# A change to a kernel

A Trainium2 kernel in raw Bass. Each change is traced through the code before it is run; then its result is given, and at the end why.

## The inputs

From the reference program:

~~~python
D_MODEL = 1024
BATCH = 1
SEQ = 512
DEPTH = 2
D_MIX = D_MODEL
D_LRU = D_MIX // 2
H_LRU = 8
LRU_BLK = D_LRU // H_LRU
CONV_W = 4
LRU_C = 8.0
D_NSA = D_MIX - D_LRU
HEAD_DIM = 64
N_HEADS = D_NSA // HEAD_DIM
N_KV = 2
GROUP = N_HEADS // N_KV
KV_W = N_KV * HEAD_DIM
CMP_LEN = 32
CMP_STRIDE = 16
CMP_HID = 256
SLC_BLK = 64
SLC_TOPK = 16
WINDOW = 512
WIN_QBLK = 128
SLC_QBLK = 64
ROPE_THETA = 10000.0
EPS = 1e-6
NEG = -1e30
FORCE_BONUS = 1e4
SCALE = HEAD_DIM ** -0.5
D_IN = 2 * D_LRU + 2 * D_NSA + 6 * KV_W + 3 * N_HEADS
kernel_name = 'hymba_griffin_nsa_hybrid'
F32 = jnp.float32
_drawn_inputs = setup_inputs
def setup_inputs(seed: int = 0) -> dict:
    key = jax.random.key(seed)
    ks = jax.random.split(key, 20)
    nrm = lambda k, shape, scale: jax.random.normal(k, shape, dtype=F32) * scale
    u = jax.random.uniform(ks[7], (DEPTH, D_LRU), dtype=F32, minval=0.9, maxval=0.999)
    a0 = u ** (1.0 / LRU_C)
    return {
        'x': nrm(ks[0], (BATCH, SEQ, D_MODEL), 1.0),
        'norm_g': 1.0 + nrm(ks[1], (DEPTH, D_MODEL), 0.02),
        'w_in': nrm(ks[2], (DEPTH, D_MODEL, D_IN), D_MODEL ** -0.5),
        'conv_w': nrm(ks[3], (DEPTH, CONV_W, D_LRU), CONV_W ** -0.5),
        'conv_b': nrm(ks[4], (DEPTH, D_LRU), 0.02),
        'lru_wa': nrm(ks[5], (DEPTH, H_LRU, LRU_BLK, LRU_BLK), LRU_BLK ** -0.5),
        'lru_ba': nrm(ks[6], (DEPTH, D_LRU), 0.02),
        'lru_wi': nrm(ks[8], (DEPTH, H_LRU, LRU_BLK, LRU_BLK), LRU_BLK ** -0.5),
        'lru_bi': nrm(ks[9], (DEPTH, D_LRU), 0.02),
        'lru_lambda': jnp.log(a0) - jnp.log1p(-a0),
        'cmp_pos_k': nrm(ks[10], (DEPTH, CMP_LEN, HEAD_DIM), 0.1),
        'cmp_pos_v': nrm(ks[11], (DEPTH, CMP_LEN, HEAD_DIM), 0.1),
        'cmp_k_w1': nrm(ks[12], (DEPTH, CMP_LEN * HEAD_DIM, CMP_HID), (CMP_LEN * HEAD_DIM) ** -0.5),
        'cmp_k_w2': nrm(ks[13], (DEPTH, CMP_HID, HEAD_DIM), CMP_HID ** -0.5),
        'cmp_v_w1': nrm(ks[14], (DEPTH, CMP_LEN * HEAD_DIM, CMP_HID), (CMP_LEN * HEAD_DIM) ** -0.5),
        'cmp_v_w2': nrm(ks[15], (DEPTH, CMP_HID, HEAD_DIM), CMP_HID ** -0.5),
        'w_out': nrm(ks[16], (DEPTH, D_MIX, D_MODEL), D_MIX ** -0.5),
        'final_g': 1.0 + nrm(ks[17], (D_MODEL,), 0.02),
    }
def setup_inputs(seed=0):
    import zlib
    import numpy as np
    out = dict(_drawn_inputs(seed))
    spreads = {}
    factors = {'norm_g': 4.944,
     'lru_ba': 8.0,
     'lru_bi': 8.0,
     'cmp_pos_k': 8.0,
     'cmp_pos_v': 3.366,
     'final_g': 2.875}
    for name, (base, spread) in spreads.items():
        noise = np.random.default_rng([zlib.crc32(name.encode()), seed]).standard_normal(out[name].shape)
        drawn = base * np.exp(spread * noise) if base else spread * noise
        out[name] = __import__('jax').numpy.asarray(drawn.astype(out[name].dtype))
    for name, factor in factors.items():
        out[name] = (out[name] * factor).astype(out[name].dtype)
    return out
~~~

## The kernel

This version passes the check below. Parts that the changes do not touch are left out, as marked.

~~~python
from contextlib import ExitStack
import numpy as np
import concourse.bass as bass
from concourse import mybir
F32, F32R, BF16 = mybir.dt.float32, mybir.dt.float32r, mybir.dt.bfloat16
ALU, ACT, AX = mybir.AluOpType, mybir.ActivationFunctionType, mybir.AxisListType
P = 128
D_MODEL, SEQ, DEPTH = 1024, 512, 2
D_LRU = D_NSA = 512
LRU_BLK, CONV_W = 64, 4
HD, N_KV, GROUP = 64, 2, 4
CMP_LEN, CMP_STRIDE, CMP_HID = 32, 16, 256
EPS, BIG = 1e-6, 1e30
KT = D_MODEL // P
TT = SEQ // P
CT = D_LRU // P
NC = SEQ // CMP_STRIDE - CMP_LEN // CMP_STRIDE + 1
NPAIR = CMP_LEN // 2
NBLK = N_KV * NC
NCOL = NBLK + 2
HT = CMP_HID // P
COL_U, COL_GL, COL_Q, COL_GN = 0, 512, 1024, 1536
COL_KC, COL_VC, COL_KS, COL_VS, COL_KW, COL_VW, COL_GATE = 2048, 2176, 2304, 2432, 2560, 2688, 2816
N_GATE, GATE_COLS = 24, 32
PG, PFG, PCW, PCB, PBA, PBI, PLAM, NPAR = 0, 16, 24, 56, 64, 72, 80, 88
N_STAGE, N_RING, N_SLOT, N_E, N_SWP = 4, 3, 4, 6, 2
N_PAIR_COL = 2 * P
N_START = KT
PIECES = ((8, 8) + (4,) * 8 + (2, 0), (8, 8, 8) + (4,) * 9)
COEFS_AT = {1: ((0, 0), (0, 1)), 3: ((1, 0), (1, 1)), 5: ((2, 0),), 7: ((2, 1),), 9: ((3, 0),), 11: ((3, 1),)}
GATED_AT = {6: 0, 8: 1, 10: 2}
X_ON_ACT, N_WARM, N_IDLE = (1, 2, 4, 6), 10, 6
HALF = KT * P // 2
FIRST, SECOND, LAST = "kc", "vc", "vw"
GROUPS = [(0, 0), (0, 1), (0, 2), (1, 2), (1, 0), (1, 1), (2, 0), (2, 2), (2, 1), (3, 2), (3, 0), (3, 1)]
def group_order(i):
    return [group for group in GROUPS if group[0] == i]
def group_end(key):
    if key[0] == "C":
        return (key[1], 2) if key[2] == 1 else None
    return key[1:3] if key[3:] == (1, key[1]) else None
def probs_before(i, b, pair):
    if i == 0:
        return []
    if i == 1 or (i, b) == (2, 0):
        return [(i - 1, 0, pair), (i - 1, 1, pair)]
    return [(i, 0, pair)] if b else [(i - 1, 1, pair)]
def score_steps():
    steps = []
    for i in range(TT):
        heads = [(pair, r) for pair in range(2) for r in range(2)]
        if i < 2:
            n = 2 - i
            steps += [(i, (0, 1), tuple(heads[at:at + n])) for at in range(0, 4, n)]
        else:
            steps += [(i, (b,), (head,)) for b in range(2) for head in heads]
    return steps
def parts(step):
    return [(b, *head) for head in step[2] for b in step[1]]
def exp_parts(step, n):
    if len(step[1]) == 1:
        return [(0, n)]
    return [(at, g) for at, part in enumerate(parts(step)) if part[0] == n for g in range(N_KV)]
def tile_sets():
    def unit(i, b, pair):
        return [("P", i, b, pair, k) for k in (i, *range(i))]
    sets = [[*unit(0, 0, 0), *unit(0, 1, 0), *unit(0, 0, 1), *unit(0, 1, 1)], [("C", 0), ("C", 1)]]
    sets += [[*unit(1, 1, pair), *unit(1, 0, pair)] for pair in range(2)]
    sets += [[*unit(2, b, pair), *[("C", 2 + b)] * pair] for b in range(2) for pair in range(2)]
    return sets + [unit(3, b, pair) for b in range(2) for pair in range(2)]
SETS = tile_sets()
FAR = {tiles[0] for tiles in SETS[2:-1]}
UNIT_SET = {key[1:4]: n for n, tiles in enumerate(SETS) for key in tiles if key[0] == "P"}
def attention(l):
    pieces = [("F", ("Z", l, f"gn{r}"), p) for r in range(4) for p in range(KT)]
# ... lines 76 to 79 left out
    s, taken, closing, splits, tanhs, silus, finals = [], 0, [], 0, [], [], []
    def add(*some):
        s.extend((st[0], l, *st[1:]) for st in some)
    def fill(n):
        nonlocal taken, splits
        for st in pieces[taken:taken + n]:
            s.append(st)
            if st[0] == "G":
                if st[4] == CT - 1:
                    closing.append(("GE", *st[2:4]))
            elif st[2] == KT - 1 and st[1][0] == "Z":
                closing.append(("FE", st[1][2]))
                splits += 1
            elif st[1][0] == "OL" and st[2] % CT == CT - 1:
                closing.append(("OLE", 2 * st[1][2] + st[2] // CT))
                splits += st[2] == KT - 1
                splits += st[1:] == (("OL", DEPTH - 1, KT // 2 - 1), KT - 1)
        taken += n
    def close():
        for st in closing:
            add(st)
            if st[0] == "FE":
                tanhs.append(("TANH", st[1]))
                silus.append(("SG", st[1]))
            if st[0] == "GE" and st[2] == 1:
                add(("FMEAN", st[1]))
                finals.append(("FSCALE", st[1]))
        closing.clear()
    def split(kind):
        for _ in range(splits):
            add((kind,))
    def exps(step, half):
        return ("EX", step, half)
    def ended(n):
        last = {}
        for at, tiles in enumerate(SETS):
            for key in tiles:
                last[(key[1], 2) if key[0] == "C" else key[1:3]] = at + 1
        return [group for group in GROUPS if last[group] == n]
    fill(2)
    add(("TURN", LAST), ("TURNE", LAST))
    fill(N_START - 2)
    close()
    split("HI")
    add(*tanhs, ("CS2",), *silus)
    split("LO")
    splits = 0
    tanhs, silus, late = [], [], None
    for n, tiles in enumerate(SETS, 1):
        before = PIECES[l][n - 1]
        turns = [("T", key) for key in tiles if key not in FAR]
        gaps = max(1, len(turns) - 1)
        share = [before * (gaps - at) // gaps - before * (gaps - at - 1) // gaps for at in range(gaps)] + [0]
        for at, turn in enumerate(turns):
            add(turn)
            if at == 0:
                if late:
                    add(late)
                if n == len(SETS) - 1:
                    add(*(("K", *group) for group in COEFS_AT[n]), *(("KR", *group) for group in COEFS_AT[n]))
                add(*(("O", *group) for group in ended(n - 1)))
                if n == 1:
                    add(*(("K", *group) for group in COEFS_AT[n]), *(("KR", *group) for group in COEFS_AT[n]))
            if at == min(1, len(turns) - 1):
                add(*tanhs)
                if n < len(SETS) and SETS[n][0] in FAR:
                    add(("D", SETS[n][0]))
                if 1 < n < len(SETS) - 1:
                    add(*(("K", *group) for group in COEFS_AT.get(n, ())), *(("KR", *group) for group in COEFS_AT.get(n, ())))
                add(*silus)
                tanhs, silus = [], []
                if n in GATED_AT:
                    add(("Y", GATED_AT[n]), ("YH", "n", GATED_AT[n]))
            fill(share[at])
        split("HI")
        lows, splits = splits, 0
        if n in GATED_AT:
            add(("YL", "n", GATED_AT[n]))
        late = None
        if steps:
            a, b = steps.pop(0), steps.pop(0)
            add(("S", a), ("MX", a, 0), ("MX", a, 1))
            close()
            add(("S", b), ("MX", b, 0), ("MX", b, 1), exps(a, 0), exps(a, 1), exps(b, 0))
            late = exps(b, 1)
        else:
            close()
        add(*(("W", key) for key in tiles))
        if n < len(SETS) and SETS[n][0] in FAR:
            add(("DX", SETS[n][0]))
        add(*(("LO",) for _ in range(lows)))
    i = TT - 1
    add(*(("O", *group) for group in ended(len(SETS))), ("Y", i), ("YH", "n", i), ("YL", "n", i))
    while taken < len(pieces):
        fill(CT if taken % CT == 0 else CT - taken % CT)
        split("HI")
        lows, splits = splits, 0
        close()
        add(*(("LO",) for _ in range(lows)))
        if len(finals) > 1:
            add(finals.pop(0))
    add(*finals)
    return s
def schedule():
    s = []
    for l in range(DEPTH):
        def z(name, early=()):
            if early:
                s.extend([("ZP", l, name, 0, KT // 2), *((st[0], l, *st[1:]) for st in early), ("ZP", l, name, KT // 2, KT)])
            else:
                s.append(("ZP", l, name, 0, KT))
            s.extend([("Z", l, name), ("HI", l)])
        def c1(kv, *parts):
            s.extend(("C1", l, kv, part) for part in parts)
        def add(*steps):
            s.extend((st[0], l, *st[1:]) for st in steps)
# ... lines 196 to 259 left out
def stem(name):
    return name.rstrip("0123")
def ends_chunk(st):
    return st[0] in ("Z", "ON") or (st[0] == "F" and st[2] == KT - 1)
def chunk_of(st):
    return st[1] if st[0] == "F" else st
class Plan:
    def __init__(self, sched):
        self.split = []
# ... lines 269 to 284 left out
            elif k == "S" and st[2] == score_steps()[1]:
# ... lines 286 to 312 left out
        for at, st in enumerate(sched):
# ... lines 314 to 339 left out
        self.exps, self.exps_of, count = [], {}, 0
# ... lines 341 to 350 left out
        self.turn_no = {key: n for n, key in enumerate(self.turns)}
        self.turn_bank, self.bank_turns = [], []
        for key in self.turns:
            place = [tiles.index(key[1:]) - (tiles[0] in FAR) for tiles in SETS[-2:] if key[1:] in tiles]
            self.turn_bank.append(place[0] if place else 0)
            earlier = [n for n, bank in enumerate(self.turn_bank[:-1]) if bank == self.turn_bank[-1]]
            self.bank_turns.append(earlier[-1] if earlier else -1)
        self.near_no = dict(self.turn_no)
        self.far = [(st[1], *st[2]) for st in sched if st[0] == "D"]
        self.far_no = {key: n for n, key in enumerate(self.far)}
        self.weighed = [(st[1], *st[2]) for st in sched if st[0] == "W"]
        self.weigh_no = {key: n for n, key in enumerate(self.weighed)}
        places = {tile: n for tiles in SETS for n, tile in enumerate(tiles)}
        self.place = [places[key[1:]] for key in self.weighed]
        self.group_span = {}
        for n, key in enumerate(self.weighed):
            group = (key[0], key[2], 2) if key[1] == "C" else (key[0], *key[2:4])
            self.group_span[group] = (self.group_span.get(group, (n,))[0], n)
        self.groups = [st[1:] for st in sched if st[0] == "O"]
        self.group_no = {key: n for n, key in enumerate(self.groups)}
        self.coefs = [st[1:] for st in sched if st[0] == "K"]
        self.coef_no = {key: n for n, key in enumerate(self.coefs)}
        self.silus = {key: n for n, key in enumerate(st[1:] for st in sched if st[0] == "SG")}
        self.staged_at, count = {}, [0] * N_STAGE
        for n, key in enumerate(self.loads):
            count[n % N_STAGE] += 16 * self.pieces(key)
            self.staged_at[key] = count[n % N_STAGE]
    @staticmethod
    def pieces(key):
        if key[0] in ("ON", "OT"):
            return 2
        return 2 if key[0] == "Z" and stem(key[2]) in ("q", "gn") else 1
    @staticmethod
    def z_keys(key):
        return [key] if key[0] == "Z" else [(key[0], key[1], 2 * key[2] + mm) for mm in range(2)]
    @staticmethod
    def use(uses, key, who, banks, bank=None):
        def last(bank):
            return max((n for n, u in enumerate(uses) if u[2] == bank), default=-1)
        if bank is None:
            bank = min(range(banks), key=last)
        uses.append((key, who, bank, last(bank)))
    def freed(self, uses, n):
        who = uses[n][1]
        return who, sum(u[1] == who for u in uses[:n + 1])
def hybrid_trunk(nc, x, norm_g, w_in, conv_w, conv_b, lru_wa, lru_ba, lru_wi, lru_bi, lru_lambda,
# ... lines 397 to 404 left out
    with ctx:
        def sb(name, shape, dt=F32):
            return ctx.enter_context(nc.sbuf_tensor(name, shape, dt))
        def sem(name):
            return ctx.enter_context(nc.semaphore(name))
        def psum(name, n):
            return [ctx.enter_context(nc.psum_tensor(f"{name}{k}", [P, SEQ], F32)) for k in range(n)]
# ... lines 412 to 425 left out
        E = sb("E", [P, N_E, SEQ])
        swp = sb("swp", [P, N_SWP, SEQ])
# ... lines 428 to 434 left out
        hb, hid = sb("hb", [P, HT, NCOL]), sb("hid", [P, HT, NBLK])
# ... lines 436 to 442 left out
        soft = sb("soft", [P, 5, 8])
        nsp, psp = sb("nsp", [P, 8]), sb("psp", [P, 8])
        hba, hbi = sb("hba", [P, 8]), sb("hbi", [P, 8])
        ms, mhalf, rt = sb("ms", [P, TT]), sb("mhalf", [P, TT]), sb("rt", [P, TT])
        x_sq, table = sb("x_sq", [P, TT]), sb("table", [P, 1])
        par_row, pos_row = E[:, 0, 0:P], E[:, 0, P:2 * P]
        flat = cmpb[:, :].rearrange("p (j c) -> p j c", c=NCOL)
        sc = cmpb[:, 0:TT * 8 * NC].rearrange("p (i h c) -> p i h c", i=TT, c=NC)
        fin_sq, fin_ms, fin_rt = sb("fin_sq", [P, TT, 2]), sb("fin_ms", [P, TT]), sb("fin_rt", [P, TT])
        x_tok = probs[:, :, :].rearrange("p (t a) n -> p t (a n)", t=TT)
        dump = [E[:, 2:4, :], E[:, 4:6, :], silu_g[:, 0:2, :], silu_g[:, 2:4, :]]
        sq_tmp, sq_acc, spread_c = swp[:, 0, :], upad[:, CONV_W - 1:], [upad[:, CONV_W - 1:], probsT[:, N_SLOT, :]]
        coef_t, coef_rows = sb("coef_t", [P, 2, 32]), nc.dram_tensor("coef_rows", (2, 32, P), F32).ap()
        diag = probs[:, 0, :]
        UC, A = [probs[:, 0, :], probs[:, 1, :]], [probs[:, 2, :], probs[:, 3, :]]
        M, IU = [probs[:, 4, :], probs[:, 5, :]], [probs[:, 6, :], probs[:, 7, :]]
        THR, THI, TH, SQ = (probsT[:, n, :] for n in range(4))
        yn_hi, yn_lo = q_st[:, 0:GROUP, :], q_st[:, GROUP:2 * GROUP, :]
        z_ps, s_ps, t_ps = psum("z_ps", 2), psum("s_ps", 2), psum("t_ps", 2)
        (o_ps,), (a_ps,) = psum("o_ps", 1), psum("a_ps", 1)
        x_banks = [*t_ps, *s_ps, o_ps]
        o_banks, z_banks, aux_banks = [o_ps, a_ps], [*z_ps, o_ps], [a_ps, s_ps[1]]
        score_banks, turn_banks = [s_ps, [z_ps[1], t_ps[1]]], [t_ps[0], *s_ps, t_ps[1]]
        x_in = [sem(f"x_in{c}") for c in range(TT)]
        norm_in, par_in, tab_in, small_in = sem("norm_in"), sem("par_in"), sem("tab_in"), sem("small_in")
# ... lines 468 to 478 left out
        consts, lam_ok, exp_lam, lru_par = sem("consts"), sem("lam_ok"), sem("exp_lam"), sem("lru_par")
        x_new, h_hi_ok, h_lo_ok = sem("x_new"), sem("h_hi_ok"), sem("h_lo_ok")
        squared, sq_added, root_ok, diag_ok = sem("squared"), sem("sq_added"), sem("root_ok"), sem("diag_ok")
        gate_tanh, silu_ok = sem("gate_tanh"), sem("silu_ok")
        conv_ok, a_ok, th_ok, sq_ok, m_ok, root_m = sem("conv_ok"), sem("a_ok"), sem("th_ok"), sem("sq_ok"), sem("m_ok"), sem("root_m")
        ylru_ok, ylru_hi, ylru_lo = sem("ylru_ok"), sem("ylru_hi"), sem("ylru_lo")
        flat_ok, flat_act, hid_in, hid_tanh, hid_ok = sem("flat_ok"), sem("flat_act"), sem("hid_in"), sem("hid_tanh"), sem("hid_ok")
        rot_ok, rope_hi, rope_lo, swapped = sem("rot_ok"), sem("rope_hi"), sem("rope_lo"), [sem(f"swapped{k}") for k in range(N_SWP)]
        cs_sub, cs_exp, cs_ok = sem("cs_sub"), sem("cs_exp"), sem("cs_ok")
        min_ok, exp_ok, coef_ok, o_done = sem("min_ok"), sem("exp_ok"), sem("coef_ok"), sem("o_done")
        coef_out, spread_in = [sem(f"coef_out{k}") for k in range(2)], [sem(f"spread_in{k}") for k in range(2)]
        pt_act, pv_done = sem("pt_act"), sem("pv_done")
        blocks_ok, landed = sem("blocks_ok"), sem("landed")
        ynsa_ok, ynsa_hi, ynsa_lo = sem("ynsa_ok"), sem("ynsa_hi"), sem("ynsa_lo")
        fin_g, fin_squared, fin_read, fin_mean, fin_root = (sem("fin_g"), sem("fin_squared"), sem("fin_read"), sem("fin_mean"),
                                                            sem("fin_root"))
        fin_act, fin_dve = sem("fin_act"), sem("fin_dve")
        z_free, a_free = {"dve": z_dve, "out": x_new, "fin": fin_read}, {"dve": a_dve, "act": a_act}
        N_CONST = 10
        def wait_x(eng, m):
            by_act = m in X_ON_ACT
            eng.wait_ge(x_copied_act if by_act else x_copied, sum((k in X_ON_ACT) == by_act for k in range(m + 1)))
        def wait_z(eng, key):
            before = plan.z[z_no[key]][3]
            if before >= 0:
                who, count = plan.freed(plan.z, before)
                eng.wait_ge(z_free[who], count)
        def wait_aux(eng, key):
            before = plan.aux[aux_no[key]][3]
            if before >= 0:
                who, count = plan.freed(plan.aux, before)
                eng.wait_ge(a_free[who], count)
        def z_bank(key):
            return z_banks[plan.z[z_no[key]][2]]
        def aux_bank(key):
            return aux_banks[plan.aux[aux_no[key]][2]]
        def e_slot(key):
            return E[:, e_no[key] % N_E, :]
        def stage_of(key):
            return stage[:, load_no[key] % N_STAGE, :]
        def gate_part(key):
            return stage_of(key)[:, 0:KT * GATE_COLS].rearrange("p (k n) -> p k n", k=KT)
        def hi_count(n):
            return sum(key[2] != "gate" for key in plan.split[:n + 1])
        def split_into(n):
            key, slot = plan.split[n], n % N_RING
            if key[0] == "OT":
                return [h[:, 2 * key[2]:2 * key[2] + 2, :].rearrange("p a n -> p (a n)") for h in (h_hi, h_lo)]
            return [w_hi[:, slot, :], w_lo[:, slot, :]]
        def fin_half(t, c):
            return xT[:, c * CT:(c + 1) * CT, t * P:(t + 1) * P]
        def out_half(t, c):
            return out[0][t * P:(t + 1) * P, c * SEQ:(c + 1) * SEQ].rearrange("p (m j) -> p m j", j=P)
        def per_layer(things, l):
            return len(things) // DEPTH * l
        def wait_low(eng, n):
            eng.wait_ge(lo_dve, n + 1)
            if n < 2:
                eng.wait_ge(lo_pool, n + 1)
        def prob_cols(i, b):
            return b * (i + 1) * P if i < 2 else 0
        def wait_turned(eng, key):
            eng.wait_ge(pt_act, near_no[key] + 1)
        def wait_landed(eng, f):
            eng.wait_ge(landed, 64 * (f + 1))
        def slot_of(key):
            return probsT[:, plan.place[weigh_no[key]], :]
        def wait_slot(eng, key):
            n = weigh_no[key]
            before = [m for m in range(n) if plan.place[m] == plan.place[n]]
            if before:
                eng.wait_ge(pv_done, before[-1] + 1)
        def turn_bank(n):
            return turn_banks[plan.turn_bank[n]]
        def wait_turn_bank(eng, n):
            old = plan.bank_turns[n]
            if plan.turn_bank[n]:
                eng.wait_ge(exp_ok, plan.exps[per_layer(plan.steps, plan.turns[n][0] + 1) - (plan.turn_bank[n] < 3)])
            if old >= 0:
                wait_turned(eng, plan.turns[old])
        def scored(m, g):
            return score_banks[m % 2][g]
        def o_bank(l, i, b):
            return o_banks[group_no[(l, i, b)] % 2]
        def flat_in(eng, l, kv, g):
            name, c = ("kc", "vc")[kv], 2 * l + kv
            eng.wait_ge(z_dve, plan.freed(plan.z, z_no[("Z", l, name)])[1])
            if c >= 1:
                eng.wait_ge(a_full, aux_no[("C1", (c - 1) // 2, (c - 1) % 2)] + 1)
            if kv == 0 and l >= 1:
                eng.wait_ge(t_full, per_layer(plan.turns, l))
            tokens = e_slot((l, name))[g * HD:(g + 1) * HD, :].rearrange("p (c j h) -> p h j c", j=NPAIR // 2, h=2)
            for h in range(2):
# ... lines 572 to 577 left out
            return ins
        def x_part(eng, c):
            cols = slice(c * 2 * P, (c + 1) * 2 * P)
            eng.dma_start(x_tok[:, :, cols], x[0].rearrange("(t p) n -> p t n", p=P)[:, :, cols]).then_inc(x_in[c], 16)
        def chunk_done(n):
            return z_no[plan.z_keys(plan.split[n])[-1]] + 1
        block = ctx.enter_context(nc.Block())
        @block.sync
        def _(sync):
            def load(n):
                key = plan.loads[n]
                if n >= N_STAGE:
                    old = plan.loads[n - N_STAGE]
                    if old[0] == "C1":
                        if old[3] == 3:
                            sync.wait_ge(a_full, aux_no[old[:3]] + 1)
                        else:
                            sync.wait_ge(cmp_used, 3 * (2 * old[1] + old[2]) + old[3] + 1)
                    else:
                        sync.wait_ge(hi_split, hi_count(split_no[old]))
                        wait_low(sync, split_no[old])
                slot, done = stage_of(key), staged[n % N_STAGE]
                if key[0] == "C1":
                    _, l, kv, c = key
                    w = (cmp_k_w1, cmp_v_w1)[kv][l]
                    sync.dma_start(slot.rearrange("p (j n) -> p j n", j=4),
                                   w[c * 4 * P:(c + 1) * 4 * P, :].rearrange("(j p) n -> p j n", p=P)).then_inc(done, 16)
                    return
                if key[0] == "OT":
                    _, l, r = key
                    for g in range(N_KV):
                        at = D_LRU + (g * GROUP + r) * HD
                        sync.dma_start(slot[g * HD:(g + 1) * HD, :], w_out[l][at:at + HD, :]).then_inc(done, 16)
                    return
                dst = slot.rearrange("p (k n) -> p k n", k=KT)
                if key[0] in ("OL", "ON"):
                    _, l, j = key
                    dst2 = slot.rearrange("p (k n) -> p k n", k=CT)
                    cols = w_out[l][:, j * 2 * P:(j + 1) * 2 * P]
                    if key[0] == "OL":
                        sync.dma_start(dst2, cols[0:D_LRU, :].rearrange("(k p) n -> p k n", p=P)).then_inc(done, 16)
                        return
                    for g in range(N_KV):
                        sync.dma_start(dst2[g * HD:(g + 1) * HD, :, :],
                                       cols[D_LRU + g * GROUP * HD:D_LRU + (g + 1) * GROUP * HD, :]
                                       .rearrange("(r d) n -> d r n", d=HD)).then_inc(done, 16)
                    return
                _, l, name = key
                w = w_in[l].rearrange("(k p) n -> p k n", p=P)
                if stem(name) in ("q", "gn"):
                    at = (COL_Q if stem(name) == "q" else COL_GN) + int(name[-1]) * HD
                    for g in range(N_KV):
                        src = w[:, :, at + g * GROUP * HD:at + g * GROUP * HD + HD]
                        sync.dma_start(dst[:, :, g * HD:(g + 1) * HD], src).then_inc(done, 16)
                elif name == "gate":
                    sync.dma_start(gate_part(key),
                                   w[:, :, COL_GATE + N_GATE - GATE_COLS:COL_GATE + N_GATE]).then_inc(done, 16)
                else:
                    at = {"u": COL_U, "gl": COL_GL, "kc": COL_KC, "vc": COL_VC, "ks": COL_KS, "vs": COL_VS,
                          "kw": COL_KW, "vw": COL_VW}[stem(name)]
                    at += int(name[-1]) * P if name[-1].isdigit() else 0
                    sync.dma_start(dst, w[:, :, at:at + P]).then_inc(done, 16)
# ... lines 640 to 678 left out
            for at, st in enumerate(sched):
                kind = st[0]
                if st == ("CS2", DEPTH - 1):
                    sync.wait_ge(rot_ok, len(plan.rope))
                    for c, tab in enumerate((cosT, sinT)):
                        sync.dma_start(tab[:, :], final_g[c * SEQ:(c + 1) * SEQ].partition_broadcast(P)).then_inc(fin_g, 16)
                elif kind == "FSCALE":
                    t = st[2]
                    for c, done in enumerate((fin_act, fin_dve)):
                        if t < TT - 1 or c == 1:
                            sync.wait_ge(done, t + 1)
                            sync.dma_start(out_half(t, c), fin_half(t, c)).then_inc(stored, 16)
                elif kind == "DX":
                    key = (st[1], *st[2])
                    f = far_no[key]
                    sync.wait_ge(blocks_ok, f + 1)
                    wait_slot(sync, key)
                    for a in range(4):
                        sync.dma_start(slot_of(key)[:, a * P:(a + 1) * P],
                                       swp[32 * a:32 * a + 32, f % N_SWP, :].rearrange("b (c n) -> b c n", c=4)).then_inc(landed, 16)
                while n < len(plan.loads) and plan.load_at[n] <= at:
                    load(n)
                    if plan.loads[n][0] == "OL" and plan.loads[n][2] == 0 and plan.loads[n][1] + 1 < DEPTH:
                        small_weights(plan.loads[n][1] + 1)
                    n += 1
            sync.wait_ge(stored, 16 * 2 * TT)
        @block.gpsimd
        def _(pool):
            links = [0]
            def link(ins):
                links[0] += 1
                ins.then_inc(pool_link, 1)
                pool.wait_ge(pool_link, links[0])
# ... lines 712 to 748 left out
            def add_square(tag, m):
                n = tag * KT + m
                pool.wait_ge(squared, n + 1)
                if m == 0:
                    pool.tensor_copy(sq_acc, sq_tmp).then_inc(sq_added, 1)
                else:
                    pool.wait_ge(sq_added, n)
                    pool.tensor_tensor(sq_acc, sq_acc, sq_tmp, ALU.add).then_inc(sq_added, 1)
            def root(tag):
                if tag < 0:
                    pool.wait_ge(x_mean, 1)
                else:
                    pool.wait_ge(a_dve, plan.freed(plan.aux, aux_no[("ss", tag)])[1])
                pool.tensor_tensor(rt[:, :], ms[:, :], mhalf[:, :], ALU.pow).then_inc(root_ok, 1)
# ... lines 763 to 767 left out
            for st in sched:
# ... lines 769 to 774 left out
                elif kind == "SWAP":
# ... lines 776 to 778 left out
                    if n >= N_SWP:
                        pool.wait_ge(rot_ok, n - N_SWP + 1)
                    if name == "ks" and l >= 1:
                        pool.wait_ge(sq_added, KT * l)
                    for a in range(4):
                        pool.dma_start(swp[32 * a:32 * a + 32, n % N_SWP, :],
                                       e_slot((l, name))[32 * (a ^ 1):32 * (a ^ 1) + 32, :]).then_inc(swapped[n % N_SWP], 16)
                elif kind == "K":
                    _, l, i, b = st
                    n = plan.coef_no[(l, i, b)]
                    pool.wait_ge(coef_ok, n + 1)
                    if n >= 2:
                        pool.wait_ge(spread_in[b], 32 * (n // 2))
                    pool.dma_start(coef_rows[b].rearrange("h (a q) -> a h q", a=4), coef_t[:, b, :]).then_inc(coef_out[b], 16)
                elif kind == "KR":
                    _, l, i, b = st
# ... lines 795 to 802 left out
                    for g in range(N_KV):
                        pool.dma_start(spread_c[b][g * HD:(g + 1) * HD, :].rearrange("p (r q) -> p r q", r=GROUP),
                                       coef_rows[b][0:8, :].rearrange("(r g) q -> g r q", g=N_KV)[g].partition_broadcast(HD)).then_inc(spread_in[b], 16)
                elif kind == "FMEAN":
                    t = st[2]
# ... lines 808 to 810 left out
        def _(act):
            def split_hi(n):
                key = plan.split[n]
                if key[2] == "gate":
                    return
                act.wait_ge(staged[load_no[key] % N_STAGE], plan.staged_at[key])
                if key[0] == "OT":
                    act.wait_ge(z_full, z_no[("Z", key[1], f"gn{GROUP - 1}")] + 1)
                elif n >= N_RING:
                    act.wait_ge(z_full, chunk_done(n - N_RING))
                act.activation(split_into(n)[0], stage_of(key), ACT.Copy).then_inc(hi_split, 1)
            def norm_tile(tag, m):
                n = tag * KT + m
                if tag + 1 < DEPTH:
                    col = PG + KT + n
                    act.activation(h_hi[:, m, :], xT[:, m, :], ACT.Copy, scale=par[:, col:col + 1]).then_inc(h_hi_ok, 1)
                if n >= 1:
                    act.wait_ge(sq_added, n)
                act.activation(sq_tmp, xT[:, m, :], ACT.Square).then_inc(squared, 1)
            def rstd_in(tag):
                act.wait_ge(a_full, aux_no[("rb", tag)] + 1)
                act.activation(rstd[:, :], aux_bank(("rb", tag))[:, :], ACT.Copy).then_inc(a_act, 1)
            def evicted(l, name):
                act.wait_ge(z_dve, plan.freed(plan.z, z_no[("Z", l, name)])[1])
# ... lines 835 to 840 left out
            def x_squares(t):
                act.activation(dump[t].rearrange("p a n -> p (a n)"), x_tok[:, t, :], ACT.Square,
                               accum_out=x_sq[:, t:t + 1]).then_inc(x_squared, 1)
            def x_hi(m):
                act.wait_ge(x_turned, m + 1)
                act.activation(h_hi[:, m, :], x_banks[m % 5][:, :], ACT.Copy, scale=par[:, PG + m:PG + m + 1]).then_inc(h_hi_ok, 1)
            def x_copy(m):
                act.wait_ge(h_lo_ok, m + 1)
                act.activation(xT[:, m, :], x_banks[m % 5][:, :], ACT.Copy).then_inc(x_copied_act, 1)
            def half_hi(n, half, done):
                cols = slice(half * HALF, (half + 1) * HALF)
                act.activation(w_hi[:, n, cols], stage[:, n, cols], ACT.Copy).then_inc(done, 1)
# ... lines 853 to 875 left out
            for st in sched:
# ... lines 877 to 936 left out
                elif kind == "SILUT":
                    c = 2 * st[1] + st[2]
                    act.wait_ge(hid_in, c + 1)
                    act.activation(hid[:, :, :], hb[:, :, 0:NBLK], ACT.Tanh, scale=0.5).then_inc(hid_tanh, 1)
                elif kind == "RHI":
                    _, l, name = st
# ... lines 943 to 1011 left out
        def _(dve):
            links = [0]
            def link(ins):
                links[0] += 1
                ins.then_inc(dve_link, 1)
                dve.wait_ge(dve_link, links[0])
            def square_mean(t):
                dve.wait_ge(fin_squared, 2 * t + 2)
                dve.scalar_tensor_tensor(out=fin_ms[:, t:t + 1], in0=fin_sq[:, t, 0:1], scalar=EPS, in1=fin_sq[:, t, 1:2],
                                         op0=ALU.add, op1=ALU.add).then_inc(fin_mean, 1)
            def h_low(tag, m):
                n = (tag + 1) * KT + m
                dve.wait_ge(h_hi_ok, n + 1)
                dve.scalar_tensor_tensor(out=h_lo[:, m, :], in0=xT[:, m, :], scalar=par[:, PG + n:PG + n + 1],
                                         in1=h_hi[:, m, :].bitcast(F32), op0=ALU.mult, op1=ALU.subtract).then_inc(h_lo_ok, 1)
            def split_lo(n):
                key = plan.split[n]
                if key[2] == "gate":
                    dve.wait_ge(staged[load_no[key] % N_STAGE], plan.staged_at[key])
                    if key[1] >= 1:
                        dve.wait_ge(z_full, z_no[("Z", key[1] - 1, "gate")] + 1)
# ... lines 1033 to 1039 left out
            def mean_square(tag):
                dve.wait_ge(a_full, aux_no[("ss", tag)] + 1)
                dve.tensor_scalar(ms[:, :], aux_bank(("ss", tag))[:, 0:TT], 1.0 / D_MODEL, EPS, ALU.mult, ALU.add).then_inc(a_dve, 1)
            def diagonal(tag):
                dve.wait_ge(root_ok, tag + 2)
                for t in range(TT):
                    ins = dve.tensor_scalar(diag[:, t * P:(t + 1) * P], ident[:, :], rt[:, t:t + 1], None, ALU.mult)
                ins.then_inc(diag_ok, 1)
            def wait_e(key):
# ... lines 1049 to 1059 left out
                elif stem(name) in ("gl", "gn"):
                    dve.wait_ge(silu_ok, plan.silus[(l, name)] + 1)
                elif stem(name) == "y":
                    dve.wait_ge(ynsa_lo, TT * l + int(name[-1]) + 1)
# ... lines 1064 to 1083 left out
            def lambda_in():
                dve.wait_ge(a_dve, 3)
                dve.tensor_scalar(hba[:, :], par[:, PBA:PBA + 8], 0.5, None, ALU.mult)
                dve.tensor_scalar(hbi[:, :], par[:, PBI:PBI + 8], 0.5, None, ALU.mult)
                link(dve.tensor_scalar(LG, lam, -1.0, None, ALU.mult))
                dve.tensor_tensor(soft[:, 1, :], lam, LG, ALU.max).then_inc(lam_ok, 1)
# ... lines 1090 to 1105 left out
            def x_copy(m):
                dve.wait_ge(x_turned, m + 1)
                dve.tensor_copy(xT[:, m, :], x_banks[m % 5][:, :]).then_inc(x_copied, 1)
# ... lines 1109 to 1111 left out
            def split_lo_half(n):
                hi, lo = split_into(n)
                dve.tensor_tensor(lo[:, 0:HALF], stage_of(plan.split[n])[:, 0:HALF], hi[:, 0:HALF].bitcast(F32), ALU.subtract).then_inc(lo_dve, 1)
            def x_low(m):
                dve.wait_ge(h_hi_ok, m + 1)
                dve.scalar_tensor_tensor(out=h_lo[:, m, :], in0=x_banks[m % 5][:, :], scalar=par[:, PG + m:PG + m + 1],
                                         in1=h_hi[:, m, :].bitcast(F32), op0=ALU.mult, op1=ALU.subtract).then_inc(h_lo_ok, 1)
# ... lines 1119 to 1143 left out
            def spread(v):
                return v[:, :, :].rearrange("p i (h a) -> p (i h) a", a=1).to_broadcast([P, TT * 8, NC])
            for st in sched:
# ... lines 1147 to 1163 left out
                if kind == "SG":
                    _, l, name = st
                    sg = silu_g[:, int(name[-1]), :]
                    dve.wait_ge(gate_tanh, plan.silus[(l, name)] + 1)
                    dve.scalar_tensor_tensor(out=sg, in0=sg, scalar=1.0, in1=e_slot((l, name)),
                                             op0=ALU.add, op1=ALU.mult).then_inc(silu_ok, 1)
# ... lines 1170 to 1179 left out
                    def tap(j):
                        c = PCW + (CONV_W * l + j) * CT + t
                        return upad[:, j:j + SEQ], par[:, c:c + 1]
# ... lines 1183 to 1197 left out
                elif kind == "SCAN":
# ... lines 1199 to 1202 left out
                    link(dve.tensor_tensor_scan(UC[t % 2], A[t % 2], IU[t % 2], 0.0, ALU.mult, ALU.add))
                    dve.wait_ge(silu_ok, plan.silus[(l, f"gl{t}")] + 1)
                    dve.scalar_tensor_tensor(out=UC[t % 2], in0=UC[t % 2], scalar=0.5, in1=silu_g[:, t, :],
                                             op0=ALU.mult, op1=ALU.mult).then_inc(ylru_ok, 1)
# ... lines 1207 to 1221 left out
                elif kind == "SILU1":
                    _, l, kv = st
                    key = ("C1T", l, kv)
                    dve.wait_ge(a_full, aux_no[key] + 1)
                    dve.tensor_copy(hb[:, :, :], aux_bank(key)[:, 0:HT * NCOL].rearrange("p (m c) -> p m c", m=HT)).then_inc(a_dve, 1)
                    dve.wait_ge(a_dve, plan.freed(plan.aux, aux_no[key])[1])
                    for m in range(HT):
# ... lines 1229 to 1235 left out
                elif kind == "HIDE":
# ... lines 1237 to 1240 left out
                    if kv == 0:
                        dve.tensor_scalar(kc_bd[0:HD, 0:NC], bank[0:HD, 0:NC], 0.5, None, ALU.mult)
                        dve.tensor_scalar(kc_bd[HD:P, NC:2 * NC], bank[HD:P, NC:2 * NC], 0.5, None, ALU.mult).then_inc(a_dve, 1)
                    else:
                        dve.tensor_scalar(vc_sb[0:NBLK, 0, :], bank[0:NBLK, 0:HD], half_of[0:NBLK, 0:1], None, ALU.mult)
                        dve.tensor_scalar(vc_sb[0:NBLK, 1, :], bank[0:NBLK, 0:HD], half_of[0:NBLK, 1:2], None, ALU.mult).then_inc(a_dve, 1)
                elif kind == "CMPE":
                    _, l, name = st
# ... lines 1249 to 1254 left out
                elif kind == "ROPE":
# ... lines 1256 to 1259 left out
                    dve.wait_ge(tab_in, 16 * 5)
                    dve.wait_ge(swapped[n % N_SWP], 64 * (n // N_SWP + 1))
                    turned = swp[:, n % N_SWP, :]
                    dve.tensor_tensor(turned, turned, sinT[:, :], ALU.mult)
# ... lines 1264 to 1294 left out
                elif kind == "MX":
                    _, l, step, g = st
                    m, many, W = step_no[(l, *step)], len(parts(step)), P * (step[0] + 1)
                    if g == 0 and m >= 2:
                        dve.wait_ge(exp_ok, plan.exps[m - 1])
                    dve.wait_ge(s_full, N_KV * m + g + 1)
                    dve.tensor_reduce(mn[:, m % 2, g, 0:many], scored(m, g)[:, 0:many * W].rearrange("p (h w) -> p h w", h=many),
                                      AX.X, ALU.min).then_inc(min_ok, 1)
                elif kind == "D":
# ... lines 1304 to 1307 left out
                    if f >= N_SWP:
                        wait_landed(dve, f - N_SWP)
                    dve.transpose(swp[:, f % N_SWP, :].rearrange("p (c h a) -> p c h a", c=4, h=4),
                                  probs[:, 4 * pair:4 * pair + 4, c0:c0 + P].rearrange("p h (b c) -> p c h b", c=4)).then_inc(blocks_ok, 1)
                elif kind == "K":
                    _, l, i, b = st
# ... lines 1314 to 1322 left out
                    link(dve.tensor_tensor(c8, c8, gate, ALU.mult))
                    dve.transpose(coef_t[:, n % 2, :], coef[:, :]).then_inc(coef_ok, 1)
                elif kind == "O":
                    _, l, i, b = st
# ... lines 1327 to 1344 left out
                elif kind == "Y":
                    _, l, i = st
                    e = e_slot((l, f"y{i}")).rearrange("p (r q) -> p r q", r=GROUP)
                    dve.wait_ge(silu_ok, plan.silus[(l, "gn3")] + 1)
                    dve.wait_ge(o_done, group_no[(l, *group_order(i)[-1])] + 1)
                    dve.scalar_tensor_tensor(out=e, in0=e, scalar=0.5, in1=silu_g[:, :, i * P:(i + 1) * P],
# ... lines 1351 to 1373 left out
                elif kind == "FSCALE":
                    t = st[2]
                    dve.wait_ge(fin_root, t + 1)
                    dve.wait_ge(fin_read, 2 * t + 2)
                    dve.tensor_scalar(fin_half(t, 1), fin_half(t, 1), fin_rt[:, t:t + 1], None, ALU.mult).then_inc(fin_dve, 1)
        @block.tensor
        def _(pe):
# ... lines 1381 to 1415 left out
            def gate_chunk(key):
                n = split_no[key]
                bank = z_bank(key)
                wait_low(pe, n)
                wait_z(pe, key)
                for step in range(KT // 4):
                    for j in range(4):
                        k = 4 * step + j
                        ins = pe.matmul(bank[j * GATE_COLS:(j + 1) * GATE_COLS, :], gate_w[:, k, :], xT[:, k, :],
                                        start=(step == 0), stop=(step == KT // 4 - 1), skip_group_check=True)
                ins.then_inc(z_full, 1)
# ... lines 1427 to 1445 left out
            def sum_squares(tag):
                wait_aux(pe, ("ss", tag))
                pe.wait_ge(o_done, per_layer(plan.groups, tag + 1))
                pe.wait_ge(exp_ok, plan.exps[per_layer(plan.steps, tag + 1)])
                pe.wait_ge(sq_added, KT * (tag + 1))
                for t in range(TT):
                    ins = pe.matmul(aux_bank(("ss", tag))[:, t:t + 1], sq_acc[:, t * P:(t + 1) * P], ones[:, 0:1], start=True, stop=True)
                ins.then_inc(a_full, 1)
            def spread_rstd(tag):
                wait_aux(pe, ("rb", tag))
                pe.wait_ge(diag_ok, tag + 2)
                pe.matmul(aux_bank(("rb", tag))[:, :], ones[:, :], diag, start=True, stop=True).then_inc(a_full, 1)
            def scores(l, step):
                i, branches, heads = step
                m, W = step_no[(l, *step)], P * (i + 1)
                if m >= 2:
                    pe.wait_ge(exp_ok, plan.exps[m - 1])
                if m == per_layer(plan.steps, l) + 1:
                    who, count = plan.freed(plan.z, plan.z_before[l])
# ... lines 1465 to 1469 left out
                if i == 0:
                    last = rope_no[(l, f"q{max(2 * pair + r for pair, r in heads)}")]
                    pe.wait_ge(rope_hi, last + 1)
                    pe.wait_ge(rope_lo, last + 1)
                many, wide = len(parts(step)), len(branches) * W
# ... lines 1475 to 1533 left out
            def turn_x(m):
                if m % 2 == 0:
                    pe.wait_ge(x_in[m // 2], 16)
                if m >= 5:
                    wait_x(pe, m - 5)
                for t in range(TT):
                    ins = pe.transpose(x_banks[m % 5][:, t * P:(t + 1) * P], x_tok[:, t, m * P:(m + 1) * P], ident[:, :])
                ins.then_inc(x_turned, 1)
            def turn_params():
                pe.wait_ge(par_in, 16 * 9)
                wait_x(pe, 3)
                pe.transpose(aux_bank("params")[:, 0:NPAR], par_row[0:NPAR, :], ident[0:NPAR, 0:NPAR]).then_inc(a_full, 1)
                wait_aux(pe, "pos")
                n_pos = 2 * DEPTH * NPAIR
                pe.transpose(aux_bank("pos")[:, 0:n_pos], pos_row[0:n_pos, :], ident[0:n_pos, 0:n_pos]).then_inc(a_full, 1)
            n_norm = DEPTH * KT
            pe.wait_ge(first_consts, 1)
            def idle(n):
                for _ in range(n):
                    pe.transpose(z_ps[1][:, 0:P], ident[:, :], ident[:, :])
# ... lines 1554 to 1660 left out
_INS = ["x", "norm_g", "w_in", "conv_w", "conv_b", "lru_wa", "lru_ba", "lru_wi", "lru_bi", "lru_lambda",
        "cmp_pos_k", "cmp_pos_v", "cmp_k_w1", "cmp_k_w2", "cmp_v_w1", "cmp_v_w2", "w_out", "final_g"]
def rope_tables():
    inv = np.float32(1.0) / np.float32(10000.0) ** (np.arange(0, HD, 2, dtype=np.float32) / np.float32(HD))
    ang = (np.arange(SEQ, dtype=np.float32)[:, None] * inv[None, :].astype(np.float32)).astype(np.float32)
    c, s = np.cos(ang).T.astype(np.float32), np.sin(ang).T.astype(np.float32)
    return np.ascontiguousarray(np.concatenate([c] * 4)), np.ascontiguousarray(np.concatenate([s, -s] * 2))
def kernel(**inputs):
    import concourse.bacc as bacc
    from concourse.bass_utils import run_bass_kernel_spmd
    nc = bacc.Bacc("TRN2", target_bir_lowering=False, num_devices=1)
    arrays, args = {}, []
    named = [(name, np.ascontiguousarray(inputs[name])) for name in _INS]
    for name, a in [*named, *zip(("rope_cos", "rope_sin"), rope_tables())]:
        arrays[f"in_{name}"] = a
        args.append(nc.dram_tensor(f"in_{name}", a.shape, mybir.dt.from_np(a.dtype), kind="ExternalInput").ap())
    args.append(nc.dram_tensor("out", (1, SEQ, D_MODEL), F32, kind="ExternalOutput").ap())
    hybrid_trunk(nc, *args)
    return run_bass_kernel_spmd(nc, [arrays], core_ids=[0]).results[0]["out"]
~~~

## The check

Each version is built for the chip and then run in the instruction-level simulator with its race detector on. The run must end, and the outputs must be finite and agree with the reference within bounds. A version can fail by a data race, a semaphore race, a deadlock, NaN or inf, wrong values, a read of memory that it has not written, or a refusal by the build. The simulator fills memory that was never written with NaN and refuses most reads of bytes that still belong to an earlier tile.

## Change 1, to the kernel above

~~~diff
--- before.py
+++ after.py
@@ -23,11 +23,13 @@
 COL_KC, COL_VC, COL_KS, COL_VS, COL_KW, COL_VW, COL_GATE = 2048, 2176, 2304, 2432, 2560, 2688, 2816
 N_GATE, GATE_COLS = 24, 32
 PG, PFG, PCW, PCB, PBA, PBI, PLAM, NPAR = 0, 16, 24, 56, 64, 72, 80, 88
-N_STAGE, N_RING, N_SLOT, N_E, N_SWP = 4, 3, 4, 6, 2
+N_STAGE, N_RING, N_SLOT, N_E, N_SWP = 4, 3, 5, 6, 2
 N_PAIR_COL = 2 * P
 N_START = KT
 PIECES = ((8, 8) + (4,) * 8 + (2, 0), (8, 8, 8) + (4,) * 9)
 COEFS_AT = {1: ((0, 0), (0, 1)), 3: ((1, 0), (1, 1)), 5: ((2, 0),), 7: ((2, 1),), 9: ((3, 0),), 11: ((3, 1),)}
+LATE_O = (4, 6, 8)
+LATE_HI = (4, 6, 8)
 GATED_AT = {6: 0, 8: 1, 10: 2}
 X_ON_ACT, N_WARM, N_IDLE = (1, 2, 4, 6), 10, 6
 HALF = KT * P // 2
@@ -123,8 +125,8 @@
     split("HI")
     add(*tanhs, ("CS2",), *silus)
     split("LO")
-    splits = 0
-    tanhs, silus, late = [], [], None
+    splits = lows = 0
+    tanhs, silus, late, owed, ready = [], [], None, [], []
     for n, tiles in enumerate(SETS, 1):
         before = PIECES[l][n - 1]
         turns = [("T", key) for key in tiles if key not in FAR]
@@ -135,24 +137,32 @@
             if at == 0:
                 if late:
                     add(late)
+                if n - 1 in LATE_HI:
+                    split("HI")
+                    lows, splits = splits, 0
                 if n == len(SETS) - 1:
                     add(*(("K", *group) for group in COEFS_AT[n]), *(("KR", *group) for group in COEFS_AT[n]))
-                add(*(("O", *group) for group in ended(n - 1)))
+                add(*(("O", *group) for group in owed + ended(n - 1)[:1 if n - 1 in LATE_O else None]))
+                owed = ended(n - 1)[1:] if n - 1 in LATE_O else []
                 if n == 1:
                     add(*(("K", *group) for group in COEFS_AT[n]), *(("KR", *group) for group in COEFS_AT[n]))
+                if n == 2:
+                    add(*tanhs)
+                    tanhs = []
             if at == min(1, len(turns) - 1):
                 add(*tanhs)
                 if n < len(SETS) and SETS[n][0] in FAR:
-                    add(("D", SETS[n][0]))
-                if 1 < n < len(SETS) - 1:
-                    add(*(("K", *group) for group in COEFS_AT.get(n, ())), *(("KR", *group) for group in COEFS_AT.get(n, ())))
-                add(*silus)
-                tanhs, silus = [], []
+                    add(("D", SETS[n][0]), ("DX", SETS[n][0]))
+                if n < 3:
+                    add(*silus)
+                    silus = []
+                tanhs, ready, silus = [], silus, []
                 if n in GATED_AT:
                     add(("Y", GATED_AT[n]), ("YH", "n", GATED_AT[n]))
             fill(share[at])
-        split("HI")
-        lows, splits = splits, 0
+        if n not in LATE_HI:
+            split("HI")
+            lows, splits = lows + splits, 0
         if n in GATED_AT:
             add(("YL", "n", GATED_AT[n]))
         late = None
@@ -160,21 +170,27 @@
             a, b = steps.pop(0), steps.pop(0)
             add(("S", a), ("MX", a, 0), ("MX", a, 1))
             close()
-            add(("S", b), ("MX", b, 0), ("MX", b, 1), exps(a, 0), exps(a, 1), exps(b, 0))
+            add(("S", b), ("MX", b, 0), ("MX", b, 1), exps(a, 0), exps(a, 1), exps(b, 0), *ready)
+            if 1 < n < len(SETS) - 1:
+                add(*(("K", *group) for group in COEFS_AT.get(n, ())), *(("KR", *group) for group in COEFS_AT.get(n, ())))
             late = exps(b, 1)
         else:
             close()
         add(*(("W", key) for key in tiles))
-        if n < len(SETS) and SETS[n][0] in FAR:
-            add(("DX", SETS[n][0]))
         add(*(("LO",) for _ in range(lows)))
+        lows = 0
     i = TT - 1
-    add(*(("O", *group) for group in ended(len(SETS))), ("Y", i), ("YH", "n", i), ("YL", "n", i))
+    last = [*(("O", *group) for group in ended(len(SETS))), ("Y", i), ("YH", "n", i), ("YL", "n", i)]
+    if taken >= len(pieces):
+        add(*last)
+        last = []
     while taken < len(pieces):
         fill(CT if taken % CT == 0 else CT - taken % CT)
         split("HI")
         lows, splits = splits, 0
         close()
+        add(*last)
+        last = []
         add(*(("LO",) for _ in range(lows)))
         if len(finals) > 1:
             add(finals.pop(0))
@@ -360,7 +376,7 @@
         self.far_no = {key: n for n, key in enumerate(self.far)}
         self.weighed = [(st[1], *st[2]) for st in sched if st[0] == "W"]
         self.weigh_no = {key: n for n, key in enumerate(self.weighed)}
-        places = {tile: n for tiles in SETS for n, tile in enumerate(tiles)}
+        places = {tile: N_SLOT - 1 if tile in FAR and at % 2 == 0 else n for at, tiles in enumerate(SETS) for n, tile in enumerate(tiles)}
         self.place = [places[key[1:]] for key in self.weighed]
         self.group_span = {}
         for n, key in enumerate(self.weighed):
@@ -452,7 +468,7 @@
         x_tok = probs[:, :, :].rearrange("p (t a) n -> p t (a n)", t=TT)
         dump = [E[:, 2:4, :], E[:, 4:6, :], silu_g[:, 0:2, :], silu_g[:, 2:4, :]]
         sq_tmp, sq_acc, spread_c = swp[:, 0, :], upad[:, CONV_W - 1:], [upad[:, CONV_W - 1:], probsT[:, N_SLOT, :]]
-        coef_t, coef_rows = sb("coef_t", [P, 2, 32]), nc.dram_tensor("coef_rows", (2, 32, P), F32).ap()
+        coef_t, coef_rows = hb[:, :, 0:32], nc.dram_tensor("coef_rows", (2, 32, P), F32).ap()
         diag = probs[:, 0, :]
         UC, A = [probs[:, 0, :], probs[:, 1, :]], [probs[:, 2, :], probs[:, 3, :]]
         M, IU = [probs[:, 4, :], probs[:, 5, :]], [probs[:, 6, :], probs[:, 7, :]]
~~~

### Trace

1. The diff, hunk by hunk.
 - `N_SLOT` 4→5. It moves `spread_c[1] = probsT[:, N_SLOT, :]` from index 4 to 5. `LATE_O` and `LATE_HI` are new.
 - `attention`: `owed` and `ready` are added, and `lows` now starts at 0 before the loop and is carried. HI after sets 4, 6, 8 moves into the next iteration, and part of the O steps is delayed.
 - `("DX", ...)` moves from after the W steps to directly behind `("D", ...)`. The K/KR steps and late SG steps move behind the exps.
 - The last `O/Y/YH/YL` moves behind the first tail `fill` and `close`.
 - `places`: the FAR tile of an even set index goes to slot 4, all others keep their index.
 - `coef_t` becomes `hb[:, :, 0:32]`, with no allocation of its own.

2. Sets by hand. `SETS` has 12 entries: index 0 (four tiles), 1 (C0, C1), 2-3, 4-7, 8-11. `FAR` takes the first tile of indices 2..10, nine per layer. Places are 4 for indices 2, 4, 6, 8, 10 and 0 for 3, 5, 7, 9. Set 11's first tile is not FAR and uses slot 0. `wait_slot` searches earlier weighed tiles by `plan.place`, so it follows the new map. Slot 4 lies outside `THR, THI, TH, SQ` (0..3) and outside `spread_c[1]` (5). No slot overlap.

3. Is `probsT` large enough for index 5? Its allocation is in left-out lines. The passing code indexed `N_SLOT` there too, so either form is possible and nothing printed decides it. Growth would be 2048 bytes less 256 for `coef_t`; no total can be formed.

4. `coef_t` on `hb`. `NC` = 31, `NBLK` = 62, `NCOL` = 64, so `hb` is [P, 2, 64] and columns 0:32 fit. Each `coef_t[:, b, :]` is still 32 adjacent fp32. Who else touches `hb`? SILU1 writes it on VectorE, SILUT reads it on ScalarE with `hid_tanh`, and SILU2 reads it on VectorE, all for the compression. Layer 1's SILU1 must follow layer 0's DMA reads of `coef_t`. KR's spread follows `coef_out`, and O is the consumer of the spread. O's own wait and SILU2's wait on `hid_tanh` are in left-out lines, and nothing printed contradicts them.

5. O order. `ended(4)` = (1,0),(1,1); `ended(6)` = (2,0),(2,2); `ended(8)` = (2,1),(3,2). Iteration 5 emits (1,0), 6 emits (1,1), 7 (2,0), 8 (2,2), 9 (2,1), 10 (3,2), 11 (3,0), tail (3,1). That is `GROUPS` order. Banks alternate by `group_no % 2`. Group 6 weighs at 5 after O of group 4. Group 7 weighs at 6 after O of 5, 8 at 7 after 6, 9 at 8 after 7, 10 at 9 after 8, and 11 at 11 after 9. No cycle there. Y(1) at iteration 8 needs (1,1) from 6; Y(2) at 10 needs (2,1) from 9.

6. K and SG. K(2,0) at iteration 5 precedes its O at 7, K(2,1) at 7 precedes 9, K(3,0) at 9 precedes 11. `spread_c[b]` is last read by the O of the previous row, also earlier: KR(2,0) at 5 follows O(1,0) at 5. Layer 0's gn3 closes in iteration 4, its TANH comes in 5, and `ready` emits its SG in 5, ahead of Y(0) at 6. `ready` is emitted only under `if steps`; 20 score steps in pairs cover these iterations.

7. Late HI. After iteration 4 `splits` is carried, and iteration 5 emits HI and sets `lows`; its end adds new splits and emits the LOs. Counts of HI and LO agree. The chunk is three ahead in the ring, so PE has other chunks to work on. Closed by `lows = lows + splits` followed by `lows = 0`.

8. The moved DX. It waits `blocks_ok` ≥ f+1 and `wait_slot`, then starts four DMAs, each `.then_inc(landed, 16)`. There is one semaphore `landed` for all tiles. Its consumers wait `eng.wait_ge(landed, 64 * (f + 1))`. Is tile f always landed before DX(f+1) starts?
 Before the change: every FAR tile was in slot 0, so DX(f+1) had to wait for `pv_done` of tile f, whose W needs tile f landed. At most one tile was in flight.
 After it: f=0 is set index 2, slot 4, issued in iteration 2. f=1 is set index 3, slot 0, issued in iteration 3 behind the second turn. Its `wait_slot` finds C0 of set index 1, weighed at the end of iteration 2. Tile 0 is weighed only at the end of iteration 3, so that wait says nothing about tile 0's DMAs.

9. Does another wait restore the order? D(1) has f = 1 < `N_SWP`, so it takes no `wait_landed`, and `blocks_ok` ≥ 2 says only that VectorE finished its transposes. VectorE's O steps before D(1) concern groups of sets 1 and 2, with no FAR tile among them. The sync queue's `load` waits name `hi_split`, the lows, `a_full` and `cmp_used`, none derived from `landed`. The left-out lines of D fetch its indices and exp wait; its printed landed wait is for f-2.

10. A middle trip, f=4 (set index 6, slot 4) and f=5 (index 7, slot 0). DX(5) waits for `pv_done` of index 5's tile, f=3. D(5) waits `landed` ≥ 64·4 = 256, tile 3 again. Tile 4 may still be in flight. The wait for tile 4 is `landed` ≥ 320. Starting from 256, three DMAs of tile 4 plus one of tile 5 (16 each), or a mix of their partial increments, also reach 320. W for tile 4 could then read `probsT` slot 4 before its last 32-partition block has landed.

11. Are the two orders fixed by sharing the sync queue? The Trainium skill's DMA page says completion is not FIFO per issuing engine. It says of two DMAs in flight on one semaphore that the wait can pass before the earlier has landed: one semaphore per in-flight slot. The same code keeps `swapped`, `spread_in` and `coef_out` per slot, while `landed` stayed single. The suspicion holds, first for `landed` ≥ 64 with DX(0) and DX(1) both outstanding.

12. The tail. In layer 0, 8 + 50 = 58 pieces are taken, so the first `fill(2)` completes a half chunk already begun, then O(3,1) follows. Whether a tail piece waits on the final O in layer 1 lies in left-out lines; not decided here.

13. Weighing. Slots, O order, K order and the HI/LO counts stand. The double-slotting of the FAR tile removes the serialisation that made the single `landed` count safe, and it does so from the first two FAR tiles of layer 0. This fault is independent of unseen lines and appears as a wait that increments of a later transfer can meet. Lesser risks are the size of `probsT` and the tail banks. The forecast is that the detector reports a semaphore race on `landed`.

Verdict before the run: it fails with a semaphore race (chance of passing: 15 in 100).

### Result

The version failed with a semaphore race.

~~~text
SemaphoreRace: PE (I-4281) waits for semaphore $182 landed >= 64, which can be met by SP (I-188) (incremented it to 16), SP (I-189) (incremented it to 32), SP (I-190) (incremented it to 48), SP (I-191) (incremented it to 64) and also by SP (I-190) (incremented it to 48), SP (I-191) (incremented it to 64), SP (I-198) (incremented it to 80), SP (I-199) (incremented it to 96): on hardware the wait may pass after either.
~~~

## Trying a fix

Steps 8 to 11 found this fault. SP I-188 to I-191 are the four DMAs of f=0; I-198 and I-199 belong to f=1. PE I-4281's `landed >= 64` accepts their mixture. A semaphore per `f % N_SWP` keeps the two-slot overlap.

~~~diff
--- before.py
+++ after.py
@@ -505,5 +505,5 @@
         coef_out, spread_in = [sem(f"coef_out{k}") for k in range(2)], [sem(f"spread_in{k}") for k in range(2)]
         pt_act, pv_done = sem("pt_act"), sem("pv_done")
-        blocks_ok, landed = sem("blocks_ok"), sem("landed")
+        blocks_ok, landed = sem("blocks_ok"), [sem(f"landed{k}") for k in range(N_SWP)]
         ynsa_ok, ynsa_hi, ynsa_lo = sem("ynsa_ok"), sem("ynsa_hi"), sem("ynsa_lo")
         fin_g, fin_squared, fin_read, fin_mean, fin_root = (sem("fin_g"), sem("fin_squared"), sem("fin_read"), sem("fin_mean"),
@@ -557,5 +557,5 @@
             eng.wait_ge(pt_act, near_no[key] + 1)
         def wait_landed(eng, f):
-            eng.wait_ge(landed, 64 * (f + 1))
+            eng.wait_ge(landed[f % N_SWP], 64 * (f // N_SWP + 1))
         def slot_of(key):
             return probsT[:, plan.place[weigh_no[key]], :]
@@ -712,5 +712,5 @@
                     for a in range(4):
                         sync.dma_start(slot_of(key)[:, a * P:(a + 1) * P],
-                                       swp[32 * a:32 * a + 32, f % N_SWP, :].rearrange("b (c n) -> b c n", c=4)).then_inc(landed, 16)
+                                       swp[32 * a:32 * a + 32, f % N_SWP, :].rearrange("b (c n) -> b c n", c=4)).then_inc(landed[f % N_SWP], 16)
                 while n < len(plan.loads) and plan.load_at[n] <= at:
                     load(n)
~~~

D(f+2) waits for tile f on the same semaphore before it raises `blocks_ok`, and DX(f+2) waits for that. Increments of f+2 are thus ordered after those counted for f, across the layer boundary too. One more semaphore is used. A direct use of `landed` in a left-out line would break the build, and the moved K, O and tail steps or `coef_t` on `hb` may hide a second fault. Passing is more likely than not. Chance of passing: 76 in 100.

The patched version passed the check.

The pass confirms that no semaphore race on `landed` was left for the detector, and that no second fault showed behind it; the patched version was not run on a chip. The patch cures the fault: it adds no wait and gives up neither the earlier `DX` nor the second slot, for one more semaphore. That I-198 and I-199 belong to f=1 is inferred from the order of the increments. The late HI and O steps and `coef_t` on `hb` were not tested alone.

## Why change 1 failed

The rule is on the Trainium skill's DMA page and in the message: transfers that separate waits must tell apart must not be in flight on one semaphore, as later completions can fill an earlier count. The four copies of one tile may share it, since the wait asks for all four. Before the change, the single slot 0 held each `DX` until the earlier tile had been weighed, hence landed. A chip could be harmed too: PE could read stale `probsT` columns (not run).

The trace in hindsight. The trace's forecast was right. Step 8 decided it, step 9 excluded other orders, and step 11 supplied the rule.

Step 10 is false in "its last 32-partition block": each copy fills `slot_of(key)[:, a * P:(a + 1) * P]`, a 128-column block on all partitions; only the `swp` source spans 32 partitions. Its counts 256 and 320 hold.

Steps 3, 4 and 12 rested on left-out lines, and "three ahead in the ring" in step 7 was a guess. The patched version keeps the slot count, the `hb` alias and the tail order, so those doubts are settled for the simulator only.

To carry over. When a change gives alternate DMA tiles different slots or issues them earlier, check whether the old slot wait was also what kept two transfers from being in flight on one counting semaphore.
